# A change to a kernel

A Trainium2 kernel in Tile. Each change is traced through the code before it is run; then its result is given, and at the end why.

## The inputs

From the reference program:

~~~python
D_MODEL = 1024
BATCH = 1
SEQ = 512
DEPTH = 2
CHUNK = 64
N_EVEN = (DEPTH + 1) // 2
N_ODD = DEPTH // 2
EPS = 1e-6
POOL_WIDTH = D_MODEL // 2
POOL_WINDOWS = (2, 4, 8, 16)
POOL_N_GROUPS = len(POOL_WINDOWS)
POOL_GROUP = POOL_WIDTH // POOL_N_GROUPS
ATT_HEAD_DIM = 64
ATT_HEADS = (D_MODEL // 2) // ATT_HEAD_DIM
ATT_WIDTH = ATT_HEADS * ATT_HEAD_DIM
ATT_PREV_CHUNKS = 8
REL_CLIP = 256
MIX_IN = POOL_WIDTH + 3 * ATT_WIDTH
MIX_OUT = POOL_WIDTH + ATT_WIDTH
SSM_EXPAND = 2
SSM_D_INNER = SSM_EXPAND * D_MODEL
SSM_HEAD_DIM = 64
SSM_HEADS = SSM_D_INNER // SSM_HEAD_DIM
SSM_GROUPS = 8
SSM_HEADS_PER_GROUP = SSM_HEADS // SSM_GROUPS
SSM_D_STATE = 128
SSM_D_CONV = 4
SSM_CONV_DIM = SSM_D_INNER + 2 * SSM_GROUPS * SSM_D_STATE
SSM_IN = SSM_D_INNER + SSM_CONV_DIM + SSM_HEADS
DT_MIN = 0.001
DT_MAX = 0.1
MOE_GROUPS = 4
MOE_EXPERTS_PER_GROUP = 8
MOE_EXPERTS = MOE_GROUPS * MOE_EXPERTS_PER_GROUP
MOE_TOP_K = 2
MOE_D_FF = D_MODEL // 8
N_EVEN_2 = (DEPTH + 1) // 2
def setup_inputs(seed=0):
    out = dict(first_inputs(seed))
    for name, value in second_inputs(seed + 1).items():
        if name != "x":
            out[name + "_2"] = value
    return out
def setup_inputs(seed=0):
    import zlib
    import numpy as np
    out = dict(_drawn_inputs(seed))
    spreads = {}
    factors = {'pool_scale': 3.438,
     'rel_bias': 4.537,
     'ssm_conv_b': 5.634,
     'ssm_norm_w': 2.728,
     'moe_b_group': 6.864,
     'moe_b_expert': 6.677,
     'ev_q_norm_2': 8.0,
     'ev_k_norm_2': 8.0,
     'ev_v_norm_2': 3.865,
     'od_a_re_2': 64.0,
     'od_log_dt_2': 18.171,
     'od_b_re_2': 29.136,
     'od_b_im_2': 28.168,
     'od_c_re_2': 29.672,
     'od_c_im_2': 29.168,
     'ffn_conv_b_2': 3.437,
     'od_a_im_2': 6.325}
    for name, (base, spread) in spreads.items():
        noise = np.random.default_rng([zlib.crc32(name.encode()), seed]).standard_normal(out[name].shape)
        drawn = base * np.exp(spread * noise) if base else spread * noise
        out[name] = __import__('jax').numpy.asarray(drawn.astype(out[name].dtype))
    for name, factor in factors.items():
        out[name] = (out[name] * factor).astype(out[name].dtype)
    return out
~~~

## The kernel

This version passes the check below. Parts that the changes do not touch are left out, as marked.

~~~python
import math
from contextlib import ExitStack
import numpy as np
import concourse.bass as bass
import concourse.tile as tile
from concourse import mybir
F32 = mybir.dt.float32
F32R = mybir.dt.float32r
I32 = mybir.dt.int32
AF = mybir.ActivationFunctionType
ALU = mybir.AluOpType
PSUM = bass.MemoryType.PSUM
DRAM = bass.MemoryType.DRAM
ADD, MUL, SUB, MAX, MIN = ALU.add, ALU.mult, ALU.subtract, ALU.max, ALU.min
T = 512
EPS = 1e-6
# ... lines 17 to 33 left out
    at = 0
# ... lines 35 to 103 left out
def build(tc, A, out, dbg=None, upto=None, cap=CAP):
    with ExitStack() as ctx:
        _build(ctx, tc, A, out, dbg or {}, upto, cap)
def _build(ctx, tc, A, out, dbg, upto, cap):
    nc = tc.nc
    V, S, G, PE = nc.vector, nc.scalar, nc.gpsimd, nc.tensor
    def pool(stack, name, **kw):
        return stack.enter_context(tc.tile_pool(name=name, bufs=1, reuse_waits="tile", **kw))
    cp = pool(ctx, "const")
# ... lines 113 to 115 left out
    dp = pool(ctx, "dram", space=DRAM)
    def tl(p, shape, tag, bufs=1, dt=F32):
        return p.tile(list(shape), dt, name=tag, tag=tag, bufs=bufs)
    def f_(tag="f", bufs=8, n=T):
        return tl(fp, [128, n], tag, bufs)
    phase = {}
    def ps_(tag="ps", bufs=3):
        return tl(pp if tag in ("ps", "pm") else phase["px"], [128, T], tag, bufs)
    def dump(name, aps):
        if name in dbg:
            for c, ap in enumerate(aps):
                nc.sync.dma_start(dbg[name][c], ap)
    cols = tl(cp, A["cols"].shape, "cols")
    nc.scalar.dma_start(cols, A["cols"])
    def C(name, j=0, n=1):
        o = _COLS[name][0]
        return cols[:, o + j:o + j + n]
# ... lines 133 to 139 stand in the diff
    ident = tl(cp, [128, 128], "ident")
    V.tensor_scalar(ident, jp, 0.0, None, op0=ALU.is_equal)
    before = tl(cp, [128, 128], "before")
    V.tensor_scalar(before, jp, 0.0, None, op0=ALU.is_gt)
    upto_m = tl(cp, [128, 128], "upto_m")
    V.tensor_scalar(upto_m, jp, 0.0, None, op0=ALU.is_ge)
    cmask = tl(cp, [128, 128], "cmask")
    V.tensor_scalar(cmask, jp, 0.0, -1e30, op0=ALU.is_gt, op1=MUL)
    ones = tl(cp, [128, 128], "ones")
    V.memset(ones, 1.0)
    blk2 = tl(cp, [128, 2], "blk2")
# ... lines 151 to 153 left out
    def split(src, hi, lo, scale=None):
# ... lines 155 to 160 left out
    def hl(p, bufs, src=None, scale=None):
        hi = tl(p, [128, T], "hi", bufs, F32R)
        lo = tl(p, [128, T], "lo", bufs, F32R)
        if src is not None:
            split(src, hi, lo, scale)
        return hi, lo
# ... lines 167 to 173 left out
    def lin(src, acts, m=128, ps=None):
        if ps is None:
            ps = ps_()
        nk = len(acts)
        k = 0
        while k < nk:
            n = min(8, nk - k)
            wh, wl = wload(src[:, k * m:(k + n) * m], n * m)
            for j in range(n):
                h, l = acts[k + j]
                a, b = wh[:, j * m:(j + 1) * m], wl[:, j * m:(j + 1) * m]
                first, last = k + j == 0, k + j == nk - 1
                PE.matmul(ps[:m], a, h, start=first, stop=False)
                PE.matmul(ps[:m], a, l, start=False, stop=False)
                PE.matmul(ps[:m], b, h, start=False, stop=last)
            k += n
        return ps
    def newton(v, n, tag):
        i = tl(fp, [128, n], tag + "i", 2, I32)
        V.tensor_scalar(i, v.bitcast(I32), 1, None, op0=ALU.logical_shift_right)
# ... lines 194 to 200 stand in the diff
        return y
    def sumsq(srcs, scale=None):
        acc = f_("acc", 1)
        for c, x in enumerate(srcs):
            q = acc if c == 0 else f_()
            if scale is None:
                S.activation(q, x, AF.Square)
            else:
                S.activation(q, x, AF.Square, scale=scale[:, c:c + 1])
            if c:
                V.tensor_tensor(acc, acc, q, op=ADD)
        st = ps_("pm", 2)
        for i in range(4):
            PE.matmul(st[:, i:i + 1], acc[:, i * 128:(i + 1) * 128], ones[:, 0:1], start=True, stop=True)
        return st
    def rstd_of(st, n=1024.0, eps=EPS, w=4, tag="rs"):
        v = tl(fp, [128, w], tag + "v", 2)
        V.tensor_scalar(v, st[:, :w], 1.0 / n, eps, op0=MUL, op1=ADD)
        return newton(v, w, tag)
    def bcast(y, tag="rb", bufs=1, p_=None):
        p = ps_("pm", 2)
        for i in range(4):
            PE.transpose(p[:, i * 128:(i + 1) * 128], y[:, i:i + 1].to_broadcast([128, 128]), ident)
        if tag is None:
            return p
        r = tl(p_ or fp, [128, T], tag, bufs)
        S.activation(r, p, AF.Copy)
        return r
    cact = tl(cp, [128, 8], "cact")
# ... lines 230 to 236 stand in the diff
            if k == 0:
                eng.tensor_scalar(acc, w, cact[:, 0:1], 1.0, op0=MUL, op1=MUL)
            elif eng is V:
                V.scalar_tensor_tensor(acc, w, cact[:, k:k + 1], acc, op0=MUL, op1=ADD)
            else:
                G.tensor_scalar(w, w, cact[:, k:k + 1], 1.0, op0=MUL, op1=MUL)
                G.tensor_tensor(acc, acc, w, op=ADD)
            yield
        st = ps_("pm", 2)
        for j in range(8):
            PE.matmul(st[:, j:j + 1], acc[:, j * 128:(j + 1) * 128], ones[:, 0:1], start=True, stop=True)
        o = slice(seg * 8, seg * 8 + 8)
        V.tensor_tensor(mods[l][:, o], st[:, :8], C(f"ada_b{l}", seg * 8, 8), op=ADD)
        if seg in (1, 4):
            n = C(f"n1_{l}", 0, 8) if seg == 1 else C(f"n2_{l}", 0, 8)
            V.scalar_tensor_tensor(mods[l][:, o], mods[l][:, o], 1.0, n, op0=ADD, op1=MUL)
        yield
    def chain(*gens):
        for g in gens:
            yield from g
    def step(g, n=1):
        for _ in range(n):
            next(g, None)
    def drain(g):
        for _ in g:
            pass
    def mod(l, seg, c):
        return mods[l][:, seg * 8 + c:seg * 8 + c + 1]
    def norm_mod(l, p, bufs, rb=None):
        if rb is None:
            rb = bcast(rstd_of(sumsq(xs)))
        acts = []
# ... lines 269 to 277 left out
        V.scalar_tensor_tensor(xs[c], ps, mod(l, seg, c), xs[c], op0=MUL, op1=ADD)
# ... lines 279 to 283 left out
    def attend(ap, h, qT, kT, vt, bias, o):
        pb = 64 * (h % 2)
        pt = tl(ap, [128, 4, T], "PT", 1)
        for i in range(4):
            w = 128 * (i + 1)
            sp = ps_("pa", 2)
# ... lines 290 to 311 left out
    def mixer0(rb):
        with ExitStack() as st:
            phase["px"] = pool(st, "px0", space=PSUM)
            hp = op = pool(st, "h0")
            ap = pool(st, "mix0")
            acts = norm_mod(0, hp, 12, rb)
            adp = pool(st, "ada0")
            av = chain(*(ada(0, s, V, adp) for s in (2, 3, 4, 5)))
# ... lines 320 to 322 left out
            pw = tl(ap, [128, 4, 128], "pw")
# ... lines 324 to 329 left out
            for g in range(4):
# ... lines 331 to 345 left out
                ys.append(y)
                if g:
                    pooled(g - 1)
            for c in range(4):
                q = tl(ap, [128, T], "q", 2)
                S.activation(q, lin(A["w_mi"][4 + c], acts), AF.Copy, scale=0.125)
                k = tl(ap, [128, T], "k", 2)
                S.activation(k, lin(A["w_mi"][8 + c], acts), AF.Copy)
                if c == 0:
                    pooled(3)
                v = f_()
                S.activation(v, lin(A["w_mi"][12 + c], acts), AF.Copy)
                v_rows(v, vt, c)
# ... lines 359 to 368 stand in the diff
            zero = f_()
            V.memset(zero, 0.0)
            for i in range(16):
                nc.scalar.dma_start(yrows[(i // 2) * 128:(i // 2 + 1) * 128, (i % 2) * 512:(i % 2 + 1) * 512], zero)
            drain(ag)
            for n in range(8):
                step(av, 3)
                residual(0, 2, n, lin(A["w_mo"][n], mixed))
        dump("xm0", xs)
    slot_n = tl(cp, [128, 128], "slot_n")
    G.iota(slot_n, pattern=[[1, 128]], base=0, channel_multiplier=0, allow_small_or_imprecise_dtypes=True)
    desc = tl(cp, [128, 8], "desc")
    G.iota(desc, pattern=[[-1, 8]], base=8, channel_multiplier=0, allow_small_or_imprecise_dtypes=True)
    tok = tl(cp, [128, 4], "tok")
    G.iota(tok, pattern=[[128, 4]], base=1, channel_multiplier=1, allow_small_or_imprecise_dtypes=True)
    def moe(l, mp):
        with ExitStack() as st:
# ... lines 386 to 390 left out
            rb = bcast(rstd_of(sumsq(xs)))
# ... lines 392 to 475 left out
            mi = tl(ep, [128, 1], "mi", 1, I32)
# ... lines 477 to 485 left out
            for a in range(2):
                t = tl(ep, [128, 4], "wot", 2)
                V.tensor_tensor(t, wt[:, a], wv[:, a], op=SUB)
                t2 = tl(ep, [128, 4, 32], "rt", 2)
# ... lines 490 to 514 left out
            for e in range(32):
# ... lines 516 to 532 left out
                hp = ps_("pa", 2)
# ... lines 534 to 536 left out
                sg = tl(ep, [128, 128], "sg", 2)
# ... lines 538 to 602 left out
        V.tensor_scalar(d, a, 2.0, None, op0=ADD)
        V.reciprocal(d, d)
        V.tensor_tensor(a, a, d, op=MUL)
        V.tensor_tensor(d, a, a, op=MUL)
# ... lines 607 to 611 left out
        V.scalar_tensor_tensor(a, a, 2.0, q, op0=MUL, op1=MUL)
        return a
    def mixer1(upto):
        with ExitStack() as st:
            phase["px"] = pool(st, "px1", space=PSUM)
            hp = pool(st, "h1")
            op = pool(st, "o1")
            ap = pool(st, "mix1")
            acts = norm_mod(1, hp, 8)
# ... lines 621 to 660 left out
            for g in range(8):
# ... lines 662 to 665 left out
                X = [conv(2 * g + j, 4) for j in range(2)]
                bp = ps_("pm", 2)
# ... lines 668 to 686 left out
                for i in range(4):
# ... lines 688 to 698 left out
                    if i:
                        cs = tl(ap, [128, 4, 128], "cs", 1)
# ... lines 701 to 707 left out
                    if i < 3:
                        xe = tl(ap, [128, 4, 64], "xe", 1)
                        V.tensor_tensor(xe, xd[:, i], de[:, i][:, :, None].to_broadcast([128, 4, 64]), op=MUL)
                        sp = ps_("pa", 1)
# ... lines 712 to 721 left out
                for j in range(2):
# ... lines 723 to 727 left out
                    S.activation(t, zp, AF.Tanh, scale=0.5)
                    V.scalar_tensor_tensor(t, t, 1.0, zp, op0=ADD, op1=MUL)
                    V.tensor_tensor(y, y, t, op=MUL)
                    gs.append(y)
                rb = bcast(rstd_of(sumsq(gs), 256.0, 4 * EPS), None)
                for j in range(2):
                    V.scalar_tensor_tensor(gs[j], gs[j], C("snw", 2 * g + j), rb, op0=MUL, op1=MUL)
                    outs.append(hl(op, 10, gs[j]))
                step(ag, 5)
                if g % 4 == 3:
                    if g == 7:
                        drain(ag)
                    for n in range(8):
# ... lines 741 to 746 stand in the diff
            phase["px"] = pool(st, "px2", space=PSUM)
            hp = pool(st, "h2")
            ap = pool(st, "mix2")
            s1 = sumsq(xs)
            r1 = rstd_of(s1, tag="ra")
            acts, fw = [], []
            for c in range(8):
                V.tensor_scalar(xs[c], xs[c], C("fin", c), None, op0=MUL)
                acts.append(hl(hp, 12, xs[c], C("nm_0", c)))
            s2 = sumsq(xs)
            v2 = tl(fp, [128, 4], "v2")
            V.tensor_tensor(v2, r1, r1, op=MUL)
            V.tensor_tensor(v2, v2, s2[:, :4], op=MUL)
# ... lines 760 to 763 left out
            rb = bcast(r12, "rb2", 1, ap)
            for c in range(8):
                V.tensor_tensor(xs[c], xs[c], rb1, op=MUL)
            dump("xf", xs)
            fps = lin(A["w_et"], acts, m=8)
            with ExitStack() as s2:
                lp = pool(s2, "lse2")
                fg = tl(lp, [8, T], "fg")
                V.tensor_tensor(fg, fps[:8], rb[:8], op=MUL)
                V.tensor_scalar(fg, fg, C("bfg")[:8], None, op0=ADD)
                l1 = log1pexp(fg, 8, lp, "ls")
                V.scalar_tensor_tensor(fg, fg, 0.0, l1, op0=MIN, op1=SUB)
                on = tl(lp, [8, T], "on")
                V.memset(on, 1.0)
# ... lines 778 to 783 stand in the diff
            mixed = [None] * 8
            for c in range(4):
                qk = []
                st_ = ps_("pm", 2)
                for a in range(2):
                    t = tl(ap, [128, T], "qk", 3)
                    V.tensor_tensor(t, lin(A["w_ei"][8 + 4 * a + c], acts), rb, op=MUL)
                    q = f_()
# ... lines 792 to 795 left out
                    qk.append(t)
# ... lines 797 to 808 left out
                v = f_()
                V.tensor_tensor(v, lin(A["w_ei"][16 + c], acts), rb, op=MUL)
                v_rows(v, vt, c)
                o = ps_("po", 1)
                for h in (2 * c, 2 * c + 1):
                    b = tl(ap, [128, T], "bias", 2)
                    nc.scalar.dma_start(b, nck_d[h:h + 1].to_broadcast([128, T]))
                    bd = tl(ap, [128, 4, 128], "biasd", 2)
                    G.tensor_tensor(bd, b.rearrange("p (i t) -> p i t", i=4),
                                    cmask[:, None, :].to_broadcast([128, 4, 128]), op=ADD)
# ... lines 819 to 825 stand in the diff
            V.tensor_tensor(ws, ws, upto_m[:, None, :].to_broadcast([128, 4, 128]), op=MUL)
            bs = tl(ap, [128, 4, 128], "bs")
            nc.scalar.dma_start(bs, A["b_sp"].partition_broadcast(128))
            ys = []
            for g in range(4):
                v = f_()
                V.tensor_tensor(v, lin(A["w_ei"][4 + g], acts), rb, op=MUL)
                S.activation(v, v, AF.Gelu_apprx_tanh)
                p = ps_("pm", 2)
                for i in range(4):
                    PE.transpose(p[:, i * 128:(i + 1) * 128], v[:, i * 128:(i + 1) * 128], ident)
                s_ = tl(ap, [128, 4], "gs", 2)
                q = f_()
# ... lines 839 to 841 left out
                r = rstd_of(s_, 128.0, EPS, 4, "rg")
                vr = f_()
                V.tensor_tensor(vr.rearrange("p (i c) -> p i c", i=4), p.rearrange("p (i c) -> p i c", i=4),
                                r[:, :, None].to_broadcast([128, 4, 128]), op=MUL)
                u = f_()
                V.tensor_tensor(u, lin(A["w_ei"][g], acts), rb, op=MUL)
                S.activation(u, u, AF.Gelu_apprx_tanh)
                sv = ps_("pa", 2)
                for i in range(4):
                    PE.matmul(sv[:, i * 128:(i + 1) * 128], vr[:, i * 128:(i + 1) * 128], ws[:, g], start=True, stop=True)
                y = tl(ap, [128, T], "gy", 2)
                V.scalar_tensor_tensor(y.rearrange("p (i t) -> p i t", i=4), sv.rearrange("p (i t) -> p i t", i=4),
# ... lines 854 to 859 stand in the diff
        dump("b2m0", xs)
    def ffn(l):
        with ExitStack() as st:
            hp = pool(st, f"hf{l}")
            op = pool(st, f"of{l}")
            ap = pool(st, f"ff{l}")
            acts = [hl(hp, 8, xs[c], C(f"nf_{l}", c)) for c in range(8)]
            rb = bcast(rstd_of(sumsq(xs)))
# ... lines 868 to 882 left out
            for n in range(8):
                p = lin(A[f"w_fd{l}"][n], act)
                V.tensor_tensor(xs[n], xs[n], p, op=ADD)
        dump(f"b2f{l}", xs)
    def ple_proj(l, p):
        pt = tl(p, [128, 2, T], "pt")
        nc.scalar.dma_start(pt, A["p"][l])
        acts = [hl(p, 2, pt[:, k]) for k in range(2)]
        o = []
        for n in range(8):
            t = tl(p, [128, T], f"pp{n}")
            S.activation(t, lin(A[f"w_pp{l}"][n], acts), AF.Copy, scale=0.5)
            o.append(t)
        return o
# ... lines 897 to 904 stand in the diff
            rb = bcast(rstd_of(sumsq(xs)))
            for n in range(8):
                t = f_()
                V.tensor_tensor(t, lin(A[f"w_pg{l}"][n], acts), rb, op=MUL)
                S.activation(t, t, AF.Tanh, scale=0.5)
# ... lines 910 to 1170 stand in the diff
            if upto == "xm0":
                return
            moe(0, mp)
            if upto == "x0":
                return
        mixer1(upto)
        if upto == "xm1":
            return
        with ExitStack() as st:
# ... lines 1180 to 1198 left out
def kernel(**inputs):
# ... lines 1200 to 1203 left out
    for name, a in layout(inputs).items():
        arrays[f"in_{name}_dram"] = a
        aps[name] = nc.dram_tensor(f"in_{name}_dram", a.shape, mybir.dt.from_np(a.dtype), kind="ExternalInput").ap()
# ... lines 1207 to 1212 left out
~~~

## The check

Each version is built for the chip and then run in the instruction-level simulator with its race detector on. The run must end, and the outputs must be finite and agree with the reference within bounds. A version can fail by a data race, a semaphore race, a deadlock, NaN or inf, wrong values, a read of memory that it has not written, or a refusal by the build. The simulator fills memory that was never written with NaN and refuses most reads of bytes that still belong to an earlier tile. Tile gives a tile its slot at its first write; tiles of one tag take their slots in the order in which the code first writes them, while other ready work may be reordered; a deadlock over slots is found when the kernel is built. The race detector takes semaphore waits and drains, with what follows from them, as order. Queue order serves between TensorE's matmuls and transposes, except in the row-tile case below; on another engine it does not order a compute instruction's write after an earlier compute instruction's read, whatever the distance. It also counts as data races, when nothing orders them, two engines on one PSUM bank and 32-partition quadrant, reads included; two matmuls from different row tiles of one tiling mode into one bank and quadrant; and two Pool instructions in which different Q7 cores both read or both write the same 16 partitions, the cores being counted from each operand's start partition. A wait on an engine's compute instruction covers its earlier compute instructions. Most reads of SBUF or PSUM bytes last written under another tensor's name are refused, padding included.

## Change 1, to the kernel above

~~~diff
--- before.py
+++ after.py
@@ -133,7 +133,7 @@
     xs = []
     for c in range(8):
         x = tl(cp, [128, T], f"x{c}")
-        nc.scalar.dma_start(x, A["x"][:, c])
+        nc.sync.dma_start(x, A["x"][:, c])
         xs.append(x)
     jp = tl(cp, [128, 128], "jp", dt=I32)
     G.iota(jp, pattern=[[1, 128]], base=0, channel_multiplier=-1)
@@ -194,7 +194,7 @@
         y = tl(fp, [128, n], tag + "y", 2)
         V.tensor_scalar(y.bitcast(I32), i, -1.0, float(0x5f3759df), op0=MUL, op1=ADD)
         t = tl(fp, [128, n], tag + "t", 2)
-        for _ in range(4):
+        for _ in range(3):
             V.tensor_tensor(t, y, y, op=MUL)
             V.scalar_tensor_tensor(t, t, -0.5, v, op0=MUL, op1=MUL)
             V.scalar_tensor_tensor(y, t, 1.5, y, op0=ADD, op1=MUL)
@@ -230,7 +230,7 @@
     S.activation(cact, C("c", 0, 8), AF.Silu)
     mods = [tl(cp, [128, 48], f"mod{l}") for l in range(2)]
     def ada(l, seg, eng, p, bufs=2):
-        acc = tl(p, [128, 1024], "acc" + ("v" if eng is V else "g"))
+        acc = tl(p, [128, 1024], "acc" + ("v" if eng is V else "g"), bufs // 8 or 1)
         for k in range(8):
             w = tl(p, [128, 1024], "aw", bufs)
             nc.sync.dma_start(w, A["ada_w"][l, k * 128:(k + 1) * 128, seg * 1024:(seg + 1) * 1024])
@@ -359,10 +359,11 @@
                 o = ps_("po", 1)
                 for h in (2 * c, 2 * c + 1):
                     b = tl(ap, [128, T], "bias", 2)
-                    nc.scalar.dma_start(b, A["rel"][h])
+                    nc.scalar.dma_start(b[:, :448], A["rel"][h][:, :448])
+                    nc.scalar.dma_start(b[64:, 448:], A["rel"][h][64:, 448:])
                     V.memset(b[0:64, 448:512], -1e30)
                     attend(ap, h, q, k, vt, lambda i, b=b: [(0, 128 * (i + 1), b[:, 384 - 128 * i:])], o)
-                    step(av, 2)
+                    step(av, 4)
                     step(ag, 2)
                 mixed[4 + c] = hl(op, 12, o)
             dump("mixed", [m[0].bitcast(F32) for m in mixed])
@@ -741,6 +742,270 @@
                         residual(1, 2, n, lin(A["w_so"][n][:, 1024 * (g // 4):], outs))
                     outs = []
         dump("xm1", xs)
+    k_d = tl(dp, [64, 16, 240], "k_d")
+    t_d = tl(dp, [8, 16, 64, 128], "t_d")
+    w_d = tl(dp, [128, 32, 2, 128], "w_d")
+    v_d = tl(dp, [128, 32, 2, 128], "v_d")
+    tab_d = tl(dp, [128, 3, 32, 64], "tab_d")
+    u_d = tl(dp, [64, 16, 8, 64], "u_d")
+    y_d = tl(dp, [64, 16, 8, 64], "y_d")
+    def s5_setup(ap, E):
+        od = tl(ap, [128, 3, 32], "od")
+        nc.scalar.dma_start(od, A["od_s"])
+        lr, li = od[:, 0], od[:, 1]
+        def n_(tag, shape=(128, 32)):
+            return tl(ap, shape, tag)
+        def tt(o, a, b, op):
+            E.tensor_tensor(o, a, b, op=op)
+            return o
+        ki = tl(ap, [128, 32], "s_ki", 1, I32)
+        kf, q, q2 = n_("s_kf"), n_("s_q"), n_("s_q2")
+        def reduce(r, unit, parts):
+            V.tensor_scalar(ki, r, 1.0 / unit, None, op0=MUL)
+            V.tensor_copy(kf, ki)
+            for c in parts:
+                V.scalar_tensor_tensor(r, kf, -c, r, op0=MUL, op1=ADD)
+        def series(o, z, cs):
+            V.tensor_scalar(o, z, cs[-1], cs[-2], op0=MUL, op1=ADD)
+            for c in cs[-3::-1]:
+                V.tensor_tensor(o, o, z, op=MUL)
+                V.tensor_scalar(o, o, c, None, op0=ADD)
+        def exp_of(o, z):
+            V.tensor_scalar(z, z, -87.0, 88.0, op0=MAX, op1=MIN)
+            reduce(z, math.log(2.0), (0.693359375, -2.1219444e-4))
+            series(o, z, [1.0 / math.factorial(n) for n in range(11)])
+            V.tensor_scalar(ki, kf, 127.0, 8388608.0, op0=ADD, op1=MUL)
+            V.tensor_tensor(o, o, ki.bitcast(F32), op=MUL)
+        dt = n_("s_dt")
+        exp_of(dt, od[:, 2])
+        mag, ph = n_("s_mag"), n_("s_ph")
+        tt(ph, lr, dt, MUL)
+        exp_of(mag, ph)
+        tt(ph, li, dt, MUL)
+        reduce(ph, math.pi / 2, (1.5703125, 4.8351287841796875e-4, 3.139164786504813e-7))
+        sn, cn = n_("s_sn"), n_("s_cn")
+        tt(q2, ph, ph, MUL)
+        series(sn, q2, [(-1.0) ** n / math.factorial(2 * n + 1) for n in range(8)])
+        tt(sn, sn, ph, MUL)
+        series(cn, q2, [(-1.0) ** n / math.factorial(2 * n) for n in range(9)])
+        V.tensor_scalar(ki, ki, 3, None, op0=ALU.bitwise_and)
+        V.tensor_copy(kf, ki)
+        ec, es = n_("s_ec"), n_("s_es")
+        for e, n in ((ec, 0.0), (es, 1.0)):
+            V.tensor_scalar(e, kf, n, None, op0=ALU.is_equal)
+            V.tensor_scalar(q, kf, n + 2.0, None, op0=ALU.is_equal)
+            tt(e, e, q, SUB)
+        yield
+        pw = n_("s_pw", (128, 32, 9, 2))
+        uc, us = n_("s_uc"), n_("s_us")
+        tt(uc, cn, ec, MUL)
+        tt(q, sn, es, MUL)
+        tt(uc, uc, q, SUB)
+        tt(us, sn, ec, MUL)
+        tt(q, cn, es, MUL)
+        tt(us, us, q, ADD)
+        ar, ai = n_("s_ar"), n_("s_ai")
+        tt(ar, uc, mag, MUL)
+        tt(ai, us, mag, MUL)
+        den, t = n_("s_den"), n_("s_t")
+        tt(den, lr, lr, MUL)
+        tt(t, li, li, MUL)
+        tt(den, den, t, ADD)
+        V.reciprocal(den, den)
+        nr, cr, ci = n_("s_nr"), n_("s_cr"), n_("s_ci")
+        V.tensor_scalar(nr, ar, -1.0, None, op0=ADD)
+        tt(cr, nr, lr, MUL)
+        tt(t, ai, li, MUL)
+        tt(cr, cr, t, ADD)
+        tt(cr, cr, den, MUL)
+        tt(ci, ai, lr, MUL)
+        tt(t, nr, li, MUL)
+        tt(ci, ci, t, SUB)
+        tt(ci, ci, den, MUL)
+        V.memset(pw[:, :, 0, 0], 1.0)
+        V.memset(pw[:, :, 0, 1], 0.0)
+        for m in range(1, 9):
+            p0, p1 = pw[:, :, m - 1, 0], pw[:, :, m - 1, 1]
+            tt(pw[:, :, m, 0], p0, ar, MUL)
+            tt(t, p1, ai, MUL)
+            tt(pw[:, :, m, 0], pw[:, :, m, 0], t, SUB)
+            tt(pw[:, :, m, 1], p0, ai, MUL)
+            tt(t, p1, ar, MUL)
+            tt(pw[:, :, m, 1], pw[:, :, m, 1], t, ADD)
+        for _ in range(3):
+            tt(mag, mag, mag, MUL)
+            tt(q, us, us, MUL)
+            tt(us, uc, us, MUL)
+            tt(us, us, us, ADD)
+            tt(uc, uc, uc, MUL)
+            tt(uc, uc, q, SUB)
+        z = n_("s_z", (128, 112))
+        V.memset(z, 0.0)
+        for c in range(8):
+            nc.scalar.dma_start(k_d.rearrange("g c m -> (g c) m")[c * 128:(c + 1) * 128, 0:112], z)
+        yield
+        for q in range(8):
+            gq = slice(4 * q, 4 * q + 4)
+            om = tl(ap, [128, 4, 4, 16], "s_om", 2)
+            nc.scalar.dma_start(om, A["od_m"][:, :, gq])
+            x = tl(ap, [128, 4, 9, 16], "s_x")
+            def cmul(re, im, pr, pi_, mr, mi, x, neg=False):
+                tt(re, pr, mr, MUL)
+                tt(x, pi_, mi, MUL)
+                tt(re, re, x, SUB)
+                tt(im, pr, mi, MUL)
+                tt(x, pi_, mr, MUL)
+                if neg:
+                    V.scalar_tensor_tensor(im.rearrange("p a b c -> p (a b c)"), im.rearrange("p a b c -> p (a b c)"),
+                                           -1.0, x.rearrange("p a b c -> p (a b c)"), op0=MUL, op1=SUB)
+                else:
+                    tt(im, im, x, ADD)
+            def wide(a, shape):
+                return a[:, :, :, None].to_broadcast(shape)
+            bb = tl(ap, [128, 2, 4, 16], "s_bb", 2)
+            xb = tl(ap, [128, 4, 16], "s_xb")
+            csh = [128, 4, 16]
+            cmul(bb[:, 0], bb[:, 1], cr[:, gq, None].to_broadcast(csh), ci[:, gq, None].to_broadcast(csh),
+                 om[:, 0], om[:, 1], xb)
+            gsh, vsh = [128, 4, 8, 16], [128, 4, 9, 16]
+            gr, gi_ = tl(ap, gsh, "s_gr"), tl(ap, gsh, "s_gi")
+            cmul(gr, gi_, wide(pw[:, gq, 0:8, 0], gsh), wide(pw[:, gq, 0:8, 1], gsh),
+                 bb[:, 0, :, None, :].to_broadcast(gsh), bb[:, 1, :, None, :].to_broadcast(gsh), x[:, :, 0:8])
+            vr, vi = tl(ap, vsh, "s_vr"), tl(ap, vsh, "s_vi")
+            cmul(vr, vi, wide(pw[:, gq, :, 0], vsh), wide(pw[:, gq, :, 1], vsh),
+                 om[:, 2, :, None, :].to_broadcast(vsh), om[:, 3, :, None, :].to_broadcast(vsh), x, True)
+            for a, v in ((0, vr), (1, vi)):
+                nc.scalar.dma_start(v_d[:, gq, a].rearrange("p g (m c) -> p g m c", c=16), v[:, :, 1:9])
+            tb = tl(ap, [128, 3, 4, 64], "s_tab")
+            xt = x.rearrange("p a b c -> p (a b c)").rearrange("p (a c) -> p a c", a=4)
+            E.tensor_copy(tb[:, 0, :, 0], uc[:, gq])
+            E.tensor_copy(tb[:, 1, :, 0], us[:, gq])
+            for b in range(6):
+                n = 1 << b
+                sh = [128, 4, n]
+                cmul(tb[:, 0, :, n:2 * n], tb[:, 1, :, n:2 * n], tb[:, 0, :, n - 1:n].to_broadcast(sh),
+                     tb[:, 1, :, n - 1:n].to_broadcast(sh), tb[:, 0, :, 0:n], tb[:, 1, :, 0:n], xt[:, :, 0:n])
+            S.activation(tb[:, 2], mag[:, gq, None].to_broadcast([128, 4, 64]), AF.Copy)
+            E.memset(tb[:, 2, :, 0:1], 0.0)
+            nc.scalar.dma_start(tab_d[:, :, gq], tb)
+            yield
+            for h in range(2):
+                p = ps_("pm", 2)
+                for g in range(2):
+                    for a, m in ((0, gr), (1, gi_)):
+                        PE.transpose(p[:, (2 * g + a) * 128:(2 * g + a + 1) * 128],
+                                     m[:, 2 * h + g].rearrange("p l c -> p (l c)"), ident)
+                w = tl(ap, [128, 2, 2, 128], "s_w", 2)
+                S.activation(w.rearrange("p g a m -> p (g a m)"), p, AF.Copy)
+                g0 = 4 * q + 2 * h
+                for l in range(8):
+                    nc.scalar.dma_start(w_d[16 * (7 - l):16 * (7 - l) + 16, g0:g0 + 2], w[16 * l:16 * l + 16])
+            for ab in range(2):
+                pr = slice(64 * ab, 64 * ab + 64)
+                p = ps_("pm", 2)
+                for e in range(4):
+                    o = p[:16, e * 128:(e + 1) * 128]
+                    PE.matmul(o, bb[pr, 0, e], vr[pr, e, 0:8].rearrange("p m c -> p (m c)"), start=True, stop=False)
+                    PE.matmul(o, bb[pr, 1, e], vi[pr, e, 0:8].rearrange("p m c -> p (m c)"), start=False, stop=True)
+                k = tl(ap, [16, 4, 128], "s_k", 2)
+                S.activation(k.rearrange("p g m -> p (g m)"), p[:16], AF.Copy)
+                g0 = 8 * q + ab
+                nc.scalar.dma_start(k_d[g0:g0 + 7:2, :, 112:240].rearrange("g c m -> c g m"), k)
+            yield
+        for t in range(8):
+            nc.scalar.dma_start(t_d[t], k_d[:, :, 112 - 16 * t:240 - 16 * t].rearrange("g c m -> c g m"))
+    def mixer3():
+        with ExitStack() as st:
+            phase["px"] = pool(st, "px3", space=PSUM)
+            ap = pool(st, "mix3")
+            hp = pool(st, "h3")
+            bp = pool(st, "s5")
+            rb = bcast(rstd_of(sumsq(xs)))
+            us, U, acts = [], [], []
+            for c in range(8):
+                u = tl(ap, [128, 8, 64], f"u{c}")
+                V.scalar_tensor_tensor(u.rearrange("p t j -> p j t"), xs[c].rearrange("p (j t) -> p j t", t=8),
+                                       C("nm_1", c), rb.rearrange("p (j t) -> p j t", t=8), op0=MUL, op1=MUL)
+                nc.sync.dma_start(u_d[8 * c:8 * c + 8].rearrange("g c t j -> (g c) (t j)"), u.rearrange("p t j -> p (t j)"))
+                us.append(u)
+                if c % 2:
+                    q = c // 2
+                    x = tl(bp, [128, 16, 64], f"U{q}")
+                    for t in range(8):
+                        nc.sync.dma_start(x[16 * t:16 * t + 16], u_d[16 * q:16 * q + 16, :, t].rearrange("g c j -> c g j"))
+                    U.append(x)
+            def states(q):
+                w = tl(bp, [128, 8, 2, 128], "w5", 4)
+                nc.sync.dma_start(w, w_d[:, 8 * q:8 * q + 8])
+                tb = tl(bp, [128, 3, 8, 64], "tab", 2)
+                nc.sync.dma_start(tb, tab_d[:, :, 8 * q:8 * q + 8])
+                s = []
+                for a in range(2):
+                    p = ps_()
+                    for e in range(8):
+                        for ab in range(2):
+                            PE.matmul(p[64 * ab:64 * ab + 64, e * 64:e * 64 + 64], w[:, e, a, 64 * ab:64 * ab + 64],
+                                      U[q][:, 2 * e + ab], start=True, stop=True)
+                    s.append(p)
+                tr, ti, rr = (tb[:, i].rearrange("p g j -> p (g j)") for i in range(3))
+                X = tl(bp, [128, 2, 8, 64], "X", 2)
+                V.memset(X[:, :, :, 0:1], 0.0)
+                b, m = [], []
+                for a in range(2):
+                    b.append(tl(bp, [128, T], f"b{a}", 2))
+                    m.append(tl(bp, [128, T], f"m{a}", 1))
+                    V.tensor_tensor(b[a], s[a], tr, op=MUL)
+                    V.tensor_tensor(m[a], s[1 - a], ti, op=MUL)
+                    G.tensor_tensor(b[a], b[a], m[a], op=SUB if a else ADD)
+                    V.tensor_tensor_scan(b[a], rr, b[a], 0.0, op0=MUL, op1=ADD)
+                for a in range(2):
+                    o = X[:, a, :, 1:]
+                    v = [y.rearrange("p (g j) -> p g j", g=8)[:, :, :63] for y in (b[0], b[1], m[a])]
+                    V.tensor_tensor(o, v[a], tb[:, 0, :, :63], op=MUL)
+                    V.tensor_tensor(v[2], v[1 - a], tb[:, 1, :, :63], op=MUL)
+                    G.tensor_tensor(o, o, v[2], op=ADD if a else SUB)
+                return X
+            def outputs(q, X):
+                tm = tl(bp, [128, 16, 128], "w5", 4)
+                nc.sync.dma_start(tm, t_d[:, :, 16 * q:16 * q + 16].rearrange("t c g m -> (t c) g m"))
+                v = tl(bp, [128, 8, 2, 128], "w5", 4)
+                nc.sync.dma_start(v, v_d[:, 8 * q:8 * q + 8])
+                for h in range(2):
+                    p = ps_("py", 2)
+                    for g in range(8):
+                        e, ab = 4 * h + g // 2, g % 2
+                        pr = slice(64 * ab, 64 * ab + 64)
+                        o = p[:, g * 64:g * 64 + 64]
+                        PE.matmul(o, tm[:, 8 * h + g], U[q][:, 8 * h + g], start=True, stop=False)
+                        for a in range(2):
+                            PE.matmul(o, v[pr, e, a], X[pr, a, e], start=False, stop=(a == 1))
+                    y = tl(bp, [128, T], "y5", 2)
+                    S.activation(y, p, AF.Copy)
+                    c = 2 * q + h
+                    for t in range(8):
+                        nc.sync.dma_start(y_d[8 * c:8 * c + 8, :, t].rearrange("g c j -> c g j"),
+                                          y[16 * t:16 * t + 16].rearrange("p (g j) -> p g j", g=8))
+                    y = f_()
+                    nc.sync.dma_start(y, y_d[8 * c:8 * c + 8].rearrange("g c t j -> (g c) (t j)"))
+                    V.scalar_tensor_tensor(y, us[c].rearrange("p t j -> p (t j)"), C("sd", c), y, op0=MUL, op1=ADD)
+                    if "s5" in dbg:
+                        nc.sync.dma_start(dbg["s5"][c], y)
+                    S.activation(y, y, AF.Gelu_apprx_tanh)
+                    acts.append(hl(hp, 8, y))
+            X = [states(0)]
+            for q in range(4):
+                if q < 3:
+                    X.append(states(q + 1))
+                outputs(q, X[q])
+            for n in range(8):
+                pa = lin(A["w_gl"][n], acts)
+                pb = lin(A["w_gl"][8 + n], acts)
+                t = f_()
+                S.activation(t, pb, AF.Tanh, scale=0.5)
+                V.scalar_tensor_tensor(t, t, 1.0, pa, op0=ADD, op1=MUL)
+                xv = xs[n].rearrange("p (j t) -> p j t", t=8)
+                V.scalar_tensor_tensor(xv, t.rearrange("p (t j) -> p j t", t=8), 0.5, xv, op0=MUL, op1=ADD)
+        dump("b2m1", xs)
     nck_d = tl(dp, [8, T], "nck_d")
     def mixer2():
         with ExitStack() as st:
@@ -778,6 +1043,9 @@
                 cs = tl(lp, [8, T], "cs")
                 V.tensor_tensor_scan(cs, on, fg, 0.0, op0=MUL, op1=SUB)
                 nc.scalar.dma_start(nck_d, cs)
+            sp = pool(st, "s5set")
+            sg = s5_setup(sp, G)
+            step(sg, 2)
             vt = tl(ap, [128, 4, T], "vt")
             gk = tl(ap, [128, 1], "gk")
             V.scalar_tensor_tensor(gk, C("kg"), 0.125, C("qg"), op0=MUL, op1=MUL)
@@ -819,7 +1087,9 @@
                     def bias(i, b=b, bd=bd):
                         r = [(0, 128 * i, b[:, :128 * i])] if i else []
                         return r + [(128 * i, 128 * (i + 1), bd[:, i])]
+                    step(sg)
                     attend(ap, h, qk[0], qk[1], vt, bias, o)
+                    step(sg)
                 mixed[4 + c] = hl(hp, 12, o)
             ws = tl(ap, [128, 4, 128], "ws")
             nc.scalar.dma_start(ws, A["w_sp"])
@@ -854,6 +1124,7 @@
                                        C("vg", g), bs[:, g:g + 1].to_broadcast([128, 4, 128]), op0=MUL, op1=ADD)
                 V.tensor_tensor(y, y, u, op=MUL)
                 mixed[g] = hl(hp, 12, y)
+            drain(sg)
             for n in range(8):
                 p = lin(A["w_eo"][n], mixed)
                 V.tensor_tensor(xs[n], xs[n], p, op=ADD)
@@ -897,8 +1168,6 @@
     def ple(l):
         with ExitStack() as st:
             hp = pool(st, f"hp{l}")
-            if l == 0:
-                s5_setup(st, G)
             pr = ple_proj(l, hp)
             hq = pool(st, f"hq{l}")
             acts = [hl(hq, 8, xs[c]) for c in range(8)]
@@ -910,261 +1179,15 @@
                 V.scalar_tensor_tensor(t, t, 1.0, pr[n], op0=ADD, op1=MUL)
                 V.tensor_tensor(xs[n], xs[n], t, op=ADD)
         dump(f"b2p{l}", xs)
-    k_d = tl(dp, [64, 16, 240], "k_d")
-    t_d = tl(dp, [8, 16, 64, 128], "t_d")
-    w_d = tl(dp, [128, 32, 2, 128], "w_d")
-    v_d = tl(dp, [128, 32, 2, 128], "v_d")
-    u_d = tl(dp, [64, 16, 8, 64], "u_d")
-    y_d = tl(dp, [64, 16, 8, 64], "y_d")
-    a8 = tl(cp, [128, 2, 2, 32], "a8")
-    def s5_setup(st, E):
-        ap = pool(st, "s5set")
-        od = tl(ap, [128, 3, 32], "od")
-        nc.scalar.dma_start(od, A["od_s"])
-        om = tl(ap, [128, 4, 32, 16], "om")
-        nc.scalar.dma_start(om, A["od_m"])
-        lr, li = od[:, 0], od[:, 1]
-        def n_(tag, shape=(128, 32)):
-            return tl(ap, shape, tag)
-        def tt(o, a, b, op):
-            E.tensor_tensor(o, a, b, op=op)
-            return o
-        ki = tl(ap, [128, 32], "s_ki", 1, I32)
-        kf, q, q2 = n_("s_kf"), n_("s_q"), n_("s_q2")
-        def reduce(r, unit, parts):
-            V.tensor_scalar(ki, r, 1.0 / unit, None, op0=MUL)
-            V.tensor_copy(kf, ki)
-            for c in parts:
-                V.scalar_tensor_tensor(r, kf, -c, r, op0=MUL, op1=ADD)
-        def series(o, z, cs):
-            V.tensor_scalar(o, z, cs[-1], cs[-2], op0=MUL, op1=ADD)
-            for c in cs[-3::-1]:
-                V.tensor_tensor(o, o, z, op=MUL)
-                V.tensor_scalar(o, o, c, None, op0=ADD)
-        def exp_of(o, z):
-            V.tensor_scalar(z, z, -87.0, 88.0, op0=MAX, op1=MIN)
-            reduce(z, math.log(2.0), (0.693359375, -2.1219444e-4))
-            series(o, z, [1.0 / math.factorial(n) for n in range(11)])
-            V.tensor_scalar(ki, kf, 127.0, 8388608.0, op0=ADD, op1=MUL)
-            V.tensor_tensor(o, o, ki.bitcast(F32), op=MUL)
-        dt = n_("s_dt")
-        exp_of(dt, od[:, 2])
-        mag, ph = n_("s_mag"), n_("s_ph")
-        tt(ph, lr, dt, MUL)
-        exp_of(mag, ph)
-        tt(ph, li, dt, MUL)
-        reduce(ph, math.pi / 2, (1.5703125, 4.8351287841796875e-4, 3.139164786504813e-7))
-        sn, cn = n_("s_sn"), n_("s_cn")
-        tt(q2, ph, ph, MUL)
-        series(sn, q2, [(-1.0) ** n / math.factorial(2 * n + 1) for n in range(8)])
-        tt(sn, sn, ph, MUL)
-        series(cn, q2, [(-1.0) ** n / math.factorial(2 * n) for n in range(9)])
-        V.tensor_scalar(ki, ki, 3, None, op0=ALU.bitwise_and)
-        V.tensor_copy(kf, ki)
-        ec, es = n_("s_ec"), n_("s_es")
-        for e, n in ((ec, 0.0), (es, 1.0)):
-            V.tensor_scalar(e, kf, n, None, op0=ALU.is_equal)
-            V.tensor_scalar(q, kf, n + 2.0, None, op0=ALU.is_equal)
-            tt(e, e, q, SUB)
-        pw = n_("s_pw", (128, 32, 9, 2))
-        ar, ai = n_("s_ar"), n_("s_ai")
-        tt(ar, cn, ec, MUL)
-        tt(q, sn, es, MUL)
-        tt(ar, ar, q, SUB)
-        tt(ai, sn, ec, MUL)
-        tt(q, cn, es, MUL)
-        tt(ai, ai, q, ADD)
-        tt(ar, ar, mag, MUL)
-        tt(ai, ai, mag, MUL)
-        den, t = n_("s_den"), n_("s_t")
-        tt(den, lr, lr, MUL)
-        tt(t, li, li, MUL)
-        tt(den, den, t, ADD)
-        V.reciprocal(den, den)
-        nr, cr, ci = n_("s_nr"), n_("s_cr"), n_("s_ci")
-        V.tensor_scalar(nr, ar, -1.0, None, op0=ADD)
-        tt(cr, nr, lr, MUL)
-        tt(t, ai, li, MUL)
-        tt(cr, cr, t, ADD)
-        tt(cr, cr, den, MUL)
-        tt(ci, ai, lr, MUL)
-        tt(t, nr, li, MUL)
-        tt(ci, ci, t, SUB)
-        tt(ci, ci, den, MUL)
-        V.memset(pw[:, :, 0, 0], 1.0)
-        V.memset(pw[:, :, 0, 1], 0.0)
-        for m in range(1, 9):
-            p0, p1 = pw[:, :, m - 1, 0], pw[:, :, m - 1, 1]
-            tt(pw[:, :, m, 0], p0, ar, MUL)
-            tt(t, p1, ai, MUL)
-            tt(pw[:, :, m, 0], pw[:, :, m, 0], t, SUB)
-            tt(pw[:, :, m, 1], p0, ai, MUL)
-            tt(t, p1, ar, MUL)
-            tt(pw[:, :, m, 1], pw[:, :, m, 1], t, ADD)
-        V.tensor_copy(a8[:, 0], pw[:, :, 8, 0][:, None, :].to_broadcast([128, 2, 32]))
-        V.tensor_scalar(a8[:, 1, 0], pw[:, :, 8, 1], -1.0, None, op0=MUL)
-        V.tensor_copy(a8[:, 1, 1], pw[:, :, 8, 1])
-        bb = n_("s_bb", (128, 2, 32, 16))
-        tb = n_("s_tb", (128, 32, 16))
-        def b16(a):
-            return a[:, :, None].to_broadcast([128, 32, 16])
-        tt(bb[:, 0], om[:, 0], b16(cr), MUL)
-        tt(tb, om[:, 1], b16(ci), MUL)
-        tt(bb[:, 0], bb[:, 0], tb, SUB)
-        tt(bb[:, 1], om[:, 1], b16(cr), MUL)
-        tt(tb, om[:, 0], b16(ci), MUL)
-        tt(bb[:, 1], bb[:, 1], tb, ADD)
-        z = n_("s_z", (128, 112))
-        V.memset(z, 0.0)
-        for c in range(8):
-            nc.scalar.dma_start(k_d.rearrange("g c m -> (g c) m")[c * 128:(c + 1) * 128, 0:112], z)
-        for q in range(8):
-            gq = slice(4 * q, 4 * q + 4)
-            def cmul(re, im, pr, pi_, mr, mi, shape, neg):
-                x = tl(ap, shape, "s_x")
-                tt(re, pr, mr, MUL)
-                tt(x, pi_, mi, MUL)
-                tt(re, re, x, SUB)
-                tt(im, pr, mi, MUL)
-                tt(x, pi_, mr, MUL)
-                if neg:
-                    V.scalar_tensor_tensor(im.rearrange("p a b c -> p (a b c)"), im.rearrange("p a b c -> p (a b c)"),
-                                           -1.0, x.rearrange("p a b c -> p (a b c)"), op0=MUL, op1=SUB)
-                else:
-                    tt(im, im, x, ADD)
-            gsh, vsh = [128, 4, 8, 16], [128, 4, 9, 16]
-            gr, gi_ = tl(ap, gsh, "s_gr"), tl(ap, gsh, "s_gi")
-            cmul(gr, gi_, pw[:, gq, 0:8, 0][:, :, :, None].to_broadcast(gsh),
-                 pw[:, gq, 0:8, 1][:, :, :, None].to_broadcast(gsh),
-                 bb[:, 0, gq, None, :].to_broadcast(gsh), bb[:, 1, gq, None, :].to_broadcast(gsh), gsh, False)
-            vr, vi = tl(ap, vsh, "s_vr"), tl(ap, vsh, "s_vi")
-            cmul(vr, vi, pw[:, gq, :, 0][:, :, :, None].to_broadcast(vsh),
-                 pw[:, gq, :, 1][:, :, :, None].to_broadcast(vsh),
-                 om[:, 2, gq, None, :].to_broadcast(vsh), om[:, 3, gq, None, :].to_broadcast(vsh), vsh, True)
-            for a, v in ((0, vr), (1, vi)):
-                nc.scalar.dma_start(v_d[:, gq, a].rearrange("p g (m c) -> p g m c", c=16), v[:, :, 1:9])
-            for h in range(2):
-                p = ps_("pm", 2)
-                for g in range(2):
-                    for a, m in ((0, gr), (1, gi_)):
-                        PE.transpose(p[:, (2 * g + a) * 128:(2 * g + a + 1) * 128],
-                                     m[:, 2 * h + g].rearrange("p l c -> p (l c)"), ident)
-                w = tl(ap, [128, 2, 2, 128], "s_w", 2)
-                S.activation(w.rearrange("p g a m -> p (g a m)"), p, AF.Copy)
-                g0 = 4 * q + 2 * h
-                for l in range(8):
-                    nc.scalar.dma_start(w_d[16 * (7 - l):16 * (7 - l) + 16, g0:g0 + 2], w[16 * l:16 * l + 16])
-            for h in range(1):
-                for ab in range(2):
-                    pr = slice(64 * ab, 64 * ab + 64)
-                    p = ps_("pm", 2)
-                    for g in range(4):
-                        e = g
-                        o = p[:16, g * 128:(g + 1) * 128]
-                        PE.matmul(o, bb[pr, 0, 4 * q + e], vr[pr, e, 0:8].rearrange("p m c -> p (m c)"),
-                                  start=True, stop=False)
-                        PE.matmul(o, bb[pr, 1, 4 * q + e], vi[pr, e, 0:8].rearrange("p m c -> p (m c)"),
-                                  start=False, stop=True)
-                    k = tl(ap, [16, 4, 128], "s_k", 2)
-                    S.activation(k.rearrange("p g m -> p (g m)"), p[:16], AF.Copy)
-                    g0 = 8 * q + ab
-                    nc.scalar.dma_start(k_d[g0:g0 + 7:2, :, 112:240].rearrange("g c m -> c g m"), k)
-        for t in range(8):
-            nc.scalar.dma_start(t_d[t], k_d[:, :, 112 - 16 * t:240 - 16 * t].rearrange("g c m -> c g m"))
-    def mixer3():
-        with ExitStack() as st:
-            phase["px"] = pool(st, "px3", space=PSUM)
-            ap = pool(st, "mix3")
-            rb = bcast(rstd_of(sumsq(xs)))
-            us = []
-            for c in range(8):
-                u = tl(ap, [128, 8, 64], f"u{c}")
-                V.scalar_tensor_tensor(u.rearrange("p t j -> p j t"), xs[c].rearrange("p (j t) -> p j t", t=8),
-                                       C("nm_1", c), rb.rearrange("p (j t) -> p j t", t=8), op0=MUL, op1=MUL)
-                nc.sync.dma_start(u_d[8 * c:8 * c + 8].rearrange("g c t j -> (g c) (t j)"), u.rearrange("p t j -> p (t j)"))
-                us.append(u)
-            with ExitStack() as s2:
-                bp = pool(s2, "s5")
-                U = [tl(bp, [128, 32, 64], f"U{h}") for h in range(2)]
-                for h in range(2):
-                    for t in range(8):
-                        nc.sync.dma_start(U[h][16 * t:16 * t + 16],
-                                          u_d[32 * h:32 * h + 32, :, t].rearrange("g c j -> c g j"))
-                sb = tl(bp, [128, 64, 2, 32], "sb")
-                for q in range(4):
-                    w = tl(bp, [128, 8, 2, 128], "w5", 2)
-                    nc.sync.dma_start(w, w_d[:, 8 * q:8 * q + 8])
-                    for a in range(2):
-                        p = ps_()
-                        for e in range(8):
-                            for ab in range(2):
-                                g = 16 * q + 2 * e + ab
-                                PE.matmul(p[64 * ab:64 * ab + 64, e * 64:e * 64 + 64], w[:, e, a, 64 * ab:64 * ab + 64],
-                                          U[g // 32][:, g % 32], start=True, stop=True)
-                        o = sb[:, :, a, 8 * q:8 * q + 8].rearrange("p j g -> p g j")
-                        S.activation(o, p.rearrange("p (g j) -> p g j", g=8), AF.Copy)
-                X = tl(bp, [128, 64, 3, 32], "X")
-                V.memset(X[:, 0], 0.0)
-                for j in range(63):
-                    t1 = tl(bp, [128, 2, 32], "t1", 2)
-                    t2 = tl(bp, [128, 2, 32], "t2", 2)
-                    V.tensor_tensor(t1, X[:, j, 0:2], a8[:, 0], op=MUL)
-                    V.tensor_tensor(t2, X[:, j, 1:3], a8[:, 1], op=MUL)
-                    V.tensor_tensor(t1, t1, sb[:, j], op=ADD)
-                    V.tensor_tensor(X[:, j + 1, 0:2], t1, t2, op=ADD)
-                    V.tensor_copy(X[:, j + 1, 2], X[:, j + 1, 0])
-                y0 = []
-                for q in range(4):
-                    tm = tl(bp, [128, 16, 128], "t5", 2)
-                    nc.sync.dma_start(tm, t_d[:, :, 16 * q:16 * q + 16].rearrange("t c g m -> (t c) g m"))
-                    for ab in range(2):
-                        p = ps_()
-                        for e in range(8):
-                            g = 16 * q + 2 * e + ab
-                            PE.matmul(p[:, e * 64:e * 64 + 64], tm[:, 2 * e + ab], U[g // 32][:, g % 32], start=True, stop=True)
-                        y = tl(bp, [128, T], f"y5_{q}_{ab}")
-                        S.activation(y, p, AF.Copy)
-                        y0.append(y)
-                for q in range(4):
-                    v = tl(bp, [128, 8, 2, 128], "w5", 2)
-                    nc.sync.dma_start(v, v_d[:, 8 * q:8 * q + 8])
-                    for ab in range(2):
-                        pr = slice(64 * ab, 64 * ab + 64)
-                        p = ps_("py", 2)
-                        for e in range(8):
-                            for a in range(2):
-                                PE.matmul(p[:, e * 64:e * 64 + 64], v[pr, e, a], X[pr, :, a, 8 * q + e],
-                                          start=(a == 0), stop=(a == 1))
-                        y = y0[2 * q + ab]
-                        V.tensor_tensor(y, y, p, op=ADD)
-                        g0 = 16 * q + ab
-                        for t in range(8):
-                            nc.sync.dma_start(y_d[g0:g0 + 15:2, :, t].rearrange("g c j -> c g j"),
-                                              y[16 * t:16 * t + 16].rearrange("p (g j) -> p g j", g=8))
-            hp = pool(st, "h3")
-            acts = []
-            for c in range(8):
-                y = f_()
-                nc.sync.dma_start(y, y_d[8 * c:8 * c + 8].rearrange("g c t j -> (g c) (t j)"))
-                V.scalar_tensor_tensor(y, us[c].rearrange("p t j -> p (t j)"), C("sd", c), y, op0=MUL, op1=ADD)
-                if "s5" in dbg:
-                    nc.sync.dma_start(dbg["s5"][c], y)
-                S.activation(y, y, AF.Gelu_apprx_tanh)
-                acts.append(hl(hp, 8, y))
-            for n in range(8):
-                pa = lin(A["w_gl"][n], acts)
-                pb = lin(A["w_gl"][8 + n], acts)
-                t = f_()
-                S.activation(t, pb, AF.Tanh, scale=0.5)
-                V.scalar_tensor_tensor(t, t, 1.0, pa, op0=ADD, op1=MUL)
-                xv = xs[n].rearrange("p (j t) -> p j t", t=8)
-                V.scalar_tensor_tensor(xv, t.rearrange("p (t j) -> p j t", t=8), 0.5, xv, op0=MUL, op1=ADD)
-        dump("b2m1", xs)
     with ExitStack() as b1:
         with ExitStack() as st:
             p = pool(st, "ada")
             rb = bcast(rstd_of(sumsq(xs)))
-            drain(chain(ada(0, 1, V, p, 16), ada(0, 0, V, p, 16)))
+            a1, a0 = ada(0, 1, V, p, 16), ada(0, 0, V, p, 16)
+            step(a1, 8)
+            step(a0, 8)
+            drain(a1)
+            drain(a0)
         with ExitStack() as st:
             mp = pool(st, "moew")
             mixer0(rb)
~~~

### Trace

1. The hunks, in order.
- `x{c}` loads move from the scalar to the sync queue.
- `newton` runs 3 trips instead of 4.
- `ada`: the `acc` tag gets `bufs // 8 or 1` slots.
- `mixer0`: the `bias` load is split in two DMAs; `step(av, 4)`.
- `s5_setup` becomes a generator with a new DRAM tile `tab_d`, per-q `s_om`, `s_bb`, `s_xb`, `s_tab`. `mixer3` is rewritten with `states` and `outputs`; tags `w5` (4), `tab`, `X`, `b`, `m`, PSUM `ps` (3) and `py` (2).
- `mixer2` opens `s5set`, steps `sg` around `attend`, drains it before `w_eo`.
- `ple` loses its `s5_setup` call; the old definitions and `a8` go.
- The two first `ada` generators are interleaved.

2. Small hunks. The `x` loads stay plain HWDGE copies, with waits from Tile. In `newton` the magic-constant guess is off by about 3.4e-2; the error goes to 1.7e-3, 4.5e-6, 3e-11, so three trips reach fp32 precision.

3. `ada` interleave. `16 // 8 = 2` slots for `accv`. `a1` writes slot 0 over 8 steps, `a0` slot 1 over 8 steps; 16 `aw` tiles fill 16 slots. `drain(a1)` issues the matmuls that read its `acc`. Both `acc` tiles are live together and both have a slot. With `bufs=2`, `0 or 1` gives 1 as before. A step past the end returns through `next(g, None)`.

4. Bias load. Is any byte of `b` unwritten or written twice? Columns 0:448 on all partitions come from the first DMA, 448:512 on partitions 64:128 from the second, 448:512 on 0:64 from `V.memset`. The three parts are disjoint and cover the tile.

5. Generator counts. `sg` has 2 + 8×2 = 18 yields. `step(sg, 2)` takes 2, and 8 heads × 2 steps take 16. `drain(sg)` issues the `t_d` copies, after all `k_d` writes. The `pm` tiles (2 slots) of the transpose segment come after `attend`; `st_` of that c is consumed in the left-out lines 792 to 808, before the h loop. SBUF use of `s5set` beside `h2` and `mix2` cannot be summed, since tiles are left out; it is about 20 KiB per partition.

6. `cmul` with `neg=True` is called only on `vr, vi` with the full 4-D `x`, so the rearrange fits. In the table, b=0 squares column 0 into column 1; b=5 multiplies column 31 by 0:32 into 32:64. Column j holds the unit of a^8 to the power j+1. `tb[:, 2]` is written by ScalarE, then column 0 is zeroed. All of `tb` is written before the `tab_d` DMA; q = 0..7 covers 32 groups.

7. Scan arithmetic. For a=0, `b = s0*tr + s1*ti`; for a=1, `b = s1*tr - s0*ti`: the input times the conjugate unit. The scan with `rr` resets at column 0 of each group. Rotating back gives `X[j+1] = a^8 X[j] + s[j]`, as the old loop had. Column 0 comes from `V.memset(X[:, :, :, 0:1], 0.0)`. GpSimd operands are SBUF tiles starting at partition 0.

8. Slots in `mixer3`. `w5` order: w0, w1, tm0, v0, w2, tm1, v1, w3. w2 needs the slot of w0, freed after the matmuls of `states(0)`. tm1 needs w1, v1 needs tm0. `X2` waits on the matmuls of `outputs(0)`, issued earlier. `ps`: `states(1)` takes its second tile once the VectorE reads of `states(0)` end. No cycle forms.

9. PSUM in `states`. `w[:, e, a, 64*ab:...]` and `U` span all 128 partitions, so both matmuls use the same row tile; they differ by output quadrant only. Queue order serves there.

10. PSUM in `outputs`. One tile `p = ps_("py", 2)`, 512 fp32, is one bank. Every output is `o = p[:, g * 64:g * 64 + 64]`, all four quadrants. Trips for h=0:
- g=0: ab=0, `pr` = 0:64; K=128 matmul from `tm`, then two K=64 matmuls `v[pr, e, a], X[pr, a, e]` from row tile 0.
- g=1: ab=1, `pr` = 64:128; K=128 matmul, then two K=64 matmuls from row tile 64.
- g=7: ab=1 again, after row tile 0 at g=6.
Are the K=64 matmuls of g=0 and g=1 ordered? They share a tiling mode (64 rows, 128 columns), differ in row tile, and write the same bank and quadrants. The Trainium skill, "PSUM — Partial Sum Buffer", states that two TensorE writes from different row tiles of one tiling mode into one bank and quadrant collide, and that software must synchronise them. Only queue order stands between them, and the check excludes it across row tiles. The removed code took a fresh `ps_("py", 2)` inside `for ab in range(2)`, one bank per row tile; that separation is gone.

11. Could a wait close it? The matmuls of g=1 wait on `tm`, `v`, `U` (DMA) and `X[64:128]` (VectorE, GpSimd), all written before `outputs` begins and not dependent on g=0. The K=128 matmul between them is an ordinary queue neighbour and carries no wait on TensorE completion. No printed line orders the pair, so this is a bank conflict at q=0, h=0, g=1.

12. Remaining places. The accumulate flags in `outputs` are sound: each `start=True` clears bits only after the previous group ended. Index check: group 16q+8h+g equals 16q+2e+ab with e = 4h+g//2. `y_d[8c:8c+8]` is filled for all 8 t before it is read back. In `s5_setup` each ab keeps its own `pm` tile.

13. Weighing. Steps 2 to 9 close. A refusal for SBUF space in `mixer2` or `mixer3` is possible and would come earlier, but the printed lines do not show it. The row-tile conflict of steps 10 and 11 is present on every schedule. The run is expected to stop with a data race on the `py` bank in the first call of `outputs`.

Verdict before the run: it fails with a data race (chance of passing: 14 in 100).

### Result

The version failed with a data race.

~~~text
PsumBankConflict: PSUM bank conflict (core 0): PE WRITE(py_16929) and the earlier PE WRITE(py_16929) both use PSUM bank 5, partitions 0-31, and nothing orders them: the earlier instruction is PE instruction #7912 and engine PE is only synchronized with PE instructions through #7876. PSUM collision: two Tensor Engine matmuls from different row tiles (stationary operands at SBUF partitions 0 and 64, tiling mode 64x128) write the same PSUM bank quadrant (partitions 0-127 and 0-127) without ordering. The PE array runs different row tiles of one tiling mode concurrently; on trn2 this is NRT error 1004 (PSUM_COLLISION) at 4 or more fp32 columns per matmul and silently wrong sums at 1-2 columns.
Prior Instruction I-16932 :  PE Matmult wait:S[Pool_49]>=645 out=[dt.float32@py_16929_set:[[512, 128], [1, 64]]] in=[dt.float32@X_16847_set+512:[[1024, 64], [1, 64]], dt.float32@w5_16927_set+128:[[2048, 64], [1, 128]]] start_tensor_calc=False stop_tensor_calc=True tile_size=(64, 128) tile_position=(0, 0) 
Current Instruction I-16934 :  PE Matmult out=[dt.float32@py_16929_set+64:[[512, 128], [1, 64]]] in=[dt.float32@X_16847_set+65536:[[1024, 64], [1, 64]], dt.float32@w5_16927_set+131072:[[2048, 64], [1, 128]]] start_tensor_calc=False stop_tensor_calc=False tile_size=(64, 128) tile_position=(64, 0) 
~~~

## Trying a fix

Steps 10 and 11 found this: I-16932 is g=0's last K=64 matmul, tile_position (0, 0), #7912; I-16934 is g=1's first, at (64, 0), both writing py_16929 in bank 5, with PE synchronised only through #7876. Here the fix gives each row tile's K=64 matmuls their own bank.

~~~diff
--- before.py
+++ after.py
@@ -972,14 +972,16 @@
                 nc.sync.dma_start(v, v_d[:, 8 * q:8 * q + 8])
                 for h in range(2):
-                    p = ps_("py", 2)
+                    pys = [ps_("py", 2) for _ in range(2)]
                     for g in range(8):
                         e, ab = 4 * h + g // 2, g % 2
                         pr = slice(64 * ab, 64 * ab + 64)
-                        o = p[:, g * 64:g * 64 + 64]
+                        o = pys[ab][:, (g // 2) * 64:(g // 2) * 64 + 64]
                         PE.matmul(o, tm[:, 8 * h + g], U[q][:, 8 * h + g], start=True, stop=False)
                         for a in range(2):
                             PE.matmul(o, v[pr, e, a], X[pr, a, e], start=False, stop=(a == 1))
                     y = tl(bp, [128, T], "y5", 2)
-                    S.activation(y, p, AF.Copy)
+                    for ab in range(2):
+                        S.activation(y.rearrange("p (e b j) -> p e b j", e=4, b=2)[:, :, ab],
+                                     pys[ab][:, :256].rearrange("p (e j) -> p e j", e=4), AF.Copy)
                     c = 2 * q + h
                     for t in range(8):
~~~

Even groups now write one py bank and odd groups the other, so each bank sees one row tile's K=64 matmuls; reuse of a slot waits for the ScalarE copy. The two copies interleave the groups back into y. The py count stays 2, both live per h, and both are freed before the next h. The risk left is a later fault in the rewritten mixer3, such as wrong values, that the conflict hid. Chance of passing: 82 in 100.

The patched version passed the check.

The run confirms that one `py` tile per row tile closes the conflict, and that the interleaved copies put the groups in the right places; the patched version was not run on a chip. The patch cures the fault. It gives up overlap: the two slots now serve one `h`, so the next `h` waits for these copies, and half of each bank stays unused. The printed code shows no other place to mend.

## Why change 1 failed

The rule that decides the case stands in the message and in the Trainium skill, "PSUM — Partial Sum Buffer": two row tiles of one tiling mode must not write one bank and quadrant unsynchronised. Disjoint columns give no protection. Before the change, a fresh `p` inside `for ab in range(2)` protected these lines. For such a pair at 64 fp32 columns per matmul, both sources give error 1004 on a chip. No chip run of this version is shown, and here a K=128 matmul stands between the two.

The trace in hindsight. Steps 10 and 11 decided it, and their main finding holds. Step 5 is false in "about 20 KiB per partition". The printed `s5set` tiles add up to 31,296 bytes, about 31 KiB: six 2,048-byte slots, four tiles of 2,304, `s_tab` at 3,072 and the small ones. Step 5 also rested on left-out lines for the release of `st_`. Step 11 is false in "all written before `outputs` begins": `tm` and `v` are loaded by the first lines of `outputs` itself, though these loads do not depend on g=0, so its conclusion stands. The first run reached `outputs`, so the build accepted the space (step 13) and found no slot cycle (steps 3, 5, 8). The trace named no second fault, and the pass of the patched version showed none.

To carry over. When a change regroups a loop of matmuls whose operands are partition slices such as `pr = slice(64 * ab, 64 * ab + 64)`, check that each row tile of one tiling mode still writes its own PSUM tile, or that a semaphore wait or a drain orders the matmuls of the two row tiles. Disjoint columns and TensorE queue order do not separate two row tiles of one tiling mode in one bank and quadrant.
